# A change to a kernel

A Trainium2 kernel in raw Bass. Each change is traced through the code before it is run; then its result is given, and at the end why.

## The inputs

From the reference program:

~~~python
D_MODEL = 2048
BATCH = 1
SEQ = 256
DEPTH = 2
DEC_BATCH = 1
DEC_SEQ = 64
PAST_LEN = 256
CHUNK = 64
N_A = (DEPTH + 1) // 2
N_C = DEPTH // 2
EPS = 1e-6
RET_HEADS = 8
RET_DK = 128
RET_DV = 128
RET_WIDTH = RET_HEADS * RET_DV
POOL_WINDOWS = (2, 4, 8, 16)
POOL_GROUPS = 4
POOL_WIDTH = D_MODEL // 2
POOL_GROUP_DIM = POOL_WIDTH // POOL_GROUPS
POOL_BUF = max(POOL_WINDOWS) - 1
IN_A = 2 * RET_HEADS * RET_DK + 2 * RET_WIDTH + POOL_WIDTH
ML_HEADS = 8
ML_DK = 128
ML_DV = 256
ML_QK = ML_HEADS * ML_DK
ML_V = ML_HEADS * ML_DV
ML_CONV = 4
IN_C = 2 * ML_QK + 2 * ML_V + 2 * ML_HEADS
D_FF = 5632
FFN_CONV = 3
kernel_name = 'streaming_retention_pool_mlstm_convffn'
_drawn_inputs = setup_inputs
def setup_inputs(seed: int = 0) -> dict:
    key = jax.random.key(seed)
    ks = iter(jax.random.split(key, 40))
    nrm = lambda shape, scale: scale * jax.random.normal(next(ks), shape, jnp.float32)
    return {
        'x_prompt': nrm((BATCH, SEQ, D_MODEL), 1.0),
        'x_sample': nrm((DEC_BATCH, DEC_SEQ, D_MODEL), 1.0),
        'state_ret': nrm((N_A, DEC_BATCH, RET_HEADS, RET_DK, RET_DV), 0.3),
        'cache_pool': nrm((N_A, DEC_BATCH, POOL_BUF, POOL_WIDTH), 1.0),
        'state_mlstm_C': nrm((N_C, DEC_BATCH, ML_HEADS, ML_DK, ML_DV), 0.3),
        'state_mlstm_n': nrm((N_C, DEC_BATCH, ML_HEADS, ML_DK), 0.3),
        'state_mlstm_m': nrm((N_C, DEC_BATCH, ML_HEADS), 1.0),
        'cache_mlstm_conv': nrm((N_C, DEC_BATCH, ML_CONV - 1, 2 * ML_QK), 1.0),
        'cache_ffn_conv': nrm((DEPTH, DEC_BATCH, FFN_CONV - 1, D_FF), 1.0),
        'norm_mix': 1.0 + nrm((DEPTH, D_MODEL), 0.02),
        'norm_ffn': 1.0 + nrm((DEPTH, D_MODEL), 0.02),
        'norm_final': 1.0 + nrm((D_MODEL,), 0.02),
        'w_in_a': nrm((N_A, D_MODEL, IN_A), D_MODEL ** -0.5),
        'w_pool': nrm((N_A, POOL_GROUPS, POOL_GROUP_DIM, POOL_GROUP_DIM), POOL_GROUP_DIM ** -0.5),
        'pool_scale': 1.0 + nrm((N_A, POOL_WIDTH), 0.1),
        'w_out_a': nrm((N_A, RET_WIDTH + POOL_WIDTH, D_MODEL), (RET_WIDTH + POOL_WIDTH) ** -0.5),
        'w_in_c': nrm((N_C, D_MODEL, IN_C), D_MODEL ** -0.5),
        'conv_c_w': nrm((N_C, ML_CONV, 2 * ML_QK), 0.5),
        'conv_c_b': nrm((N_C, 2 * ML_QK), 0.01),
        'b_i': nrm((N_C, ML_HEADS), 0.1),
        'b_f': jnp.linspace(3.0, 6.0, ML_HEADS, dtype=jnp.float32)[None, :] + nrm((N_C, ML_HEADS), 0.1),
        'ml_norm': 1.0 + nrm((N_C, ML_V), 0.02),
        'w_out_c': nrm((N_C, ML_V, D_MODEL), ML_V ** -0.5),
        'w_up': nrm((DEPTH, D_MODEL, D_FF), D_MODEL ** -0.5),
        'w_gate': nrm((DEPTH, D_MODEL, D_FF), D_MODEL ** -0.5),
        'ffn_conv_w': nrm((DEPTH, FFN_CONV, D_FF), 0.6),
        'ffn_conv_b': nrm((DEPTH, D_FF), 0.01),
        'w_down': nrm((DEPTH, D_FF, D_MODEL), D_FF ** -0.5),
    }
def setup_inputs(seed=0):
    import zlib
    import numpy as np
    out = dict(_drawn_inputs(seed))
    spreads = {}
    factors = {'norm_final': 2.91, 'ml_norm': 7.11, 'ffn_conv_b': 7.157}
    for name, (base, spread) in spreads.items():
        noise = np.random.default_rng([zlib.crc32(name.encode()), seed]).standard_normal(out[name].shape)
        drawn = base * np.exp(spread * noise) if base else spread * noise
        out[name] = __import__('jax').numpy.asarray(drawn.astype(out[name].dtype))
    for name, factor in factors.items():
        out[name] = (out[name] * factor).astype(out[name].dtype)
    return out
~~~

## The kernel

This version passes the check below. Parts that the changes do not touch are left out, as marked.

~~~python
from contextlib import ExitStack, contextmanager
import numpy as np
import concourse.bass as bass
from concourse import mybir
F32 = mybir.dt.float32
F32R = mybir.dt.float32r
ALU = mybir.AluOpType
ACT = mybir.ActivationFunctionType
P = 128
D_MODEL, SEQ, DEC_SEQ, PAST_LEN = 2048, 256, 64, 256
T = SEQ + DEC_SEQ
HEADS, DK = 8, 128
# ... lines 13 to 22 left out
WIDE_LO = 512 - T
# ... lines 24 to 47 left out
        self.at, self.width = {}, 0
    def add(self, name, width):
        self.at[name] = (self.width, width)
# ... lines 51 to 54 left out
for name, width in (("mix0", KT), ("mix1", KT), ("ffn0", KT), ("ffn1", KT), ("final", KT), ("pool_scale", 8),
# ... lines 56 to 65 left out
class Count:
    def __init__(self, sem):
        self.sem, self.base, self.n, self.i, self.per = sem, 0, 0, None, 0
    def inc(self, ins):
        ins.then_inc(self.sem, 1)
        self.n += 1
    def value(self):
        known = self.base + self.n
        return known if self.i is None else self.i * self.per + known
@contextmanager
def counted(engine, trips, per):
    for c, k in per:
        assert c.i is None
        c.base, c.n = c.base + c.n, 0
    with engine.Fori(0, trips) as i:
        for c, k in per:
            c.i, c.per = i, k
        yield i
    for c, k in per:
        assert c.n == k, (c.sem, c.n, k)
        c.base, c.n, c.i, c.per = c.base + k * trips, 0, None, 0
class Unit:
# ... lines 88 to 91 left out
    def plus(self, k):
        return Unit(self.first + k, self.i, self.per)
    def number(self, add=0):
        return self.first + add if self.i is None else self.i * self.per + (self.first + add)
    def turn(self, scale, add):
        known = self.first // RING * scale + add
        return known if self.i is None else self.i * (self.per // RING * scale) + known
# ... lines 99 to 101 left out
def trunk_kernel(nc, x_in, weights, w_pool_in, cols_in, consts_in, ret_tables_in, ret_state_in, ml_state_in,
                 y_out, ret_out, pool_out, c_out, m_out, conv_out, ffn_out, m_scratch):
    with ExitStack() as ctx:
# ... lines 105 to 114 left out
        rt = sb("rt", T)
# ... lines 116 to 129 left out
        EXT = POOL_BUF + SEQ + POOL_BUF + DEC_SEQ
# ... lines 131 to 149 left out
        QE = 3 + SEQ + 3 + DEC_SEQ
# ... lines 151 to 171 left out
        GE = 2 + SEQ + 2 + DEC_SEQ
        GW = GE - 2
        g_ext = piece(2 * GE, restart=True)
        g_conv, g_act = piece(2 * GW), piece(2 * GW)
        up = piece(2 * T)
# ... lines 177 to 182 stand in the diff
        def z_tile(t):
            return z.rearrange("p (h k t) -> p h k t", h=2, k=KT)[:, :, t, :]
        def two(ap, width=T):
            return ap.rearrange("p (m t) -> p m t", m=2)
        def tile(ap, t):
            return ap[:, bass.ds(t * T, T)]
        def tiles(ap, t):
            return ap[:, bass.ds(t * T, 2 * T)]
        def high(ap, t):
            return ap[:, bass.ds(t * 2 * T, T)]
        def low(ap, t):
            return ap[:, bass.ds(t * 2 * T + T, T)]
        def highs(ap, t):
            return two(ap[:, bass.ds(t * 2 * T, 4 * T)], 2 * T)[:, :, 0:T]
        def lows(ap, t):
            return two(ap[:, bass.ds(t * 2 * T, 4 * T)], 2 * T)[:, :, T:2 * T]
        def col(name, i=0, at=0):
            return cols[:, bass.ds(i + (COL[name] + at), 1)]
# ... lines 201 to 206 left out
        ab = ctx.enter_context(nc.psum_tensor("ab", [P, 4, 512], F32))
# ... lines 208 to 211 left out
        def lows_of(b):
            return gb[:, 2 * b:2 * b + 2, T:T + WIDE_LO]
        left_bank = ab[:, 1, :].rearrange("p (u c) -> p u c", u=2)
        def both(ap):
            return ap.unsqueeze(1).to_broadcast([P, 2, T])
        def sems(text):
            return [sem(name) for name in text.split()]
# ... lines 219 to 221 left out
        zeros_ready, first_a_hi, first_w_hi, first_a, first_w = sems(
            "zeros_ready first_a_hi first_w_hi first_a first_w")
        mix_loaded, cols_loaded, con_loaded, w_pool_loaded, ret_table_loaded, ret_s0_loaded, c_loaded = sems(
            "mix_loaded cols_loaded con_loaded w_pool_loaded ret_table_loaded ret_s0_loaded c_loaded")
        ret_stored, c_stored, y_stored, rows_stored = sems("ret_stored c_stored y_stored rows_stored")
        hi_ready, lo_ready, unit_used, pair_taken = sems("hi_ready lo_ready unit_used pair_taken")
        a_hi_ready, a_ready, sq_done, pool_step = sems("a_hi_ready a_ready sq_done pool_step")
        norm_sum, norm_std, rt_ready = sems("norm_sum norm_std rt_ready")
        first_squares, first_sum, last_added, last_squares, z_ready, rt_half = sems(
            "first_squares first_sum last_added last_squares z_ready rt_half")
        dve_step, = sems("dve_step")
        qk_raw, qk_ready, ret_intra, v_tok_ready, ret_state, mix_ready = sems(
            "qk_raw qk_ready ret_intra v_tok_ready ret_state mix_ready")
        ret_scores, v_turned, ret_summed, ret_sq_sum = sems("ret_scores v_turned ret_summed ret_sq_sum")
        gate_tanh, ret_sq, ret_std, mix_hi = sems("gate_tanh ret_sq ret_std mix_hi")
        b_ready, = sems("b_ready")
        pooled_ready, pool_summed, pool_hi = sems("pooled_ready pool_summed pool_hi")
        conv_ready, up_ready, f_ready, gelu_ready, up_hi = sems("conv_ready up_ready f_ready gelu_ready up_hi")
        gates_dve, gates_act, gates_turned, gates_tok = sems(
            "gates_dve gates_act gates_turned gates_tok")
        rows_in_dram, m_loaded = sems("rows_in_dram m_loaded")
        qk_conv, qk_tanh_ready, qk_silu, late_ready, iw_ready, dw_ready, ml_intra, vm_tok_ready = sems(
            "qk_conv qk_tanh_ready qk_silu late_ready iw_ready dw_ready ml_intra vm_tok_ready")
        ml_scores, vm_turned, ml_summed, num_sq_ready, ml_state, ml_var, ml_std, ml_rs = sems(
            "ml_scores vm_turned ml_summed num_sq_ready ml_state ml_var ml_std ml_rs")
# ... lines 247 to 254 stand in the diff
                down_unit, down_pair = unit0 + 4 * k, pair0 + k
                out.append((f, k, unit0, pair0, down_unit, down_pair))
                unit0, pair0, f = down_unit + KT // UM * (k // UK), down_pair + KT // UM, f + k
            return out
        block = ctx.enter_context(nc.Block())
        @block.sync
        def _(sp):
            def load(u):
                if u.i is not None or u.first >= RING:
                    sp.wait_ge(lo_ready, u.number(1 - RING))
                sp.dma_start(raw[:, u.slot * UW:(u.slot + 1) * UW],
                             weights[bass.ds(u.number(), 1)].rearrange("o p n -> p (o n)"))\
# ... lines 267 to 271 left out
            def head_row(array, h):
                return array[bass.ds(h, 1)].rearrange("o p n -> p (o n)")
# ... lines 274 to 317 left out
            def load_m(h):
                sp.dma_start(m_b, m_scratch[bass.ds(h, 1)].to_broadcast([P, TP])).then_inc(m_loaded, 16)
            def ml_load(h, j, i=None):
                load(Unit(U_ML + GATE_UNITS + 12 + j) if i is None else Unit(U_ML + GATE_UNITS + 24 + j, i, 12))
                if j == 2 and i is None:
# ... lines 323 to 343 left out
            sp.wait_ge(f_ready, FT)
# ... lines 345 to 353 left out
        def _(pool):
            step = Count(pool_step)
            def add_square(t, sem_, at):
# ... lines 357 to 359 left out
                step.inc(nc.gpsimd.tensor_tensor(sq_one[:], tile(x, t), tile(x, t), ALU.mult))
                pool.wait_ge(pool_step, step.value())
                step.inc(nc.gpsimd.tensor_tensor(sq_sum[:], sq_sum[:], sq_one[:], ALU.add))
            def squares(norm, pair, pairs=KT // 2):
                if norm > 1:
                    pool.wait_ge(norm_sum, norm)
                step.inc(nc.gpsimd.memset(sq_sum[:], 0.0))
                with counted(pool, pairs, [(step, 4)]) as i:
# ... lines 368 to 376 left out
        def _(pe):
            def unit(u, kg, groups, act, b, taken=None, outs=UM):
                pe.wait_ge(lo_ready, u.number(1))
                if kg == 0 and taken is not None:
# ... lines 381 to 390 left out
            def left_of(u, q, quads, act):
                for k in range(UK):
                    t = (q * UK + k) * 2 * T + T + WIDE_LO
                    w = w_hi[:, u.slot * UW:(u.slot + 2) * UW].rearrange("p (u k c) -> p u k c", u=2, k=UK)
                    last = nc.tensor.matmul(left_bank, act[:, t:t + P], w[:, :, k, :], start=q == k == 0,
                                            stop=q == quads - 1 and k == UK - 1)
# ... lines 397 to 408 stand in the diff
                    for m in range(UM):
                        for k in range(UK):
                            at, t = u.plus(p).slot * UW + (k * UM + m) * P, (q * UK + k) * 2 * T
                            nc.tensor.matmul(gb[:, 2 * p + m, :], w_hi[:, at:at + P], act[:, t:t + 512],
                                             start=q == k == 0, stop=False)
                def low_weights(p):
                    pe.wait_ge(lo_ready, u.number(p + 1))
                    for m in range(UM):
                        for k in range(UK):
                            at, t = u.plus(p).slot * UW + (k * UM + m) * P, (q * UK + k) * 2 * T
                            last = nc.tensor.matmul(bank(p, m), w_lo[:, at:at + P], act[:, t:t + T],
                                                    start=False, stop=final and k == UK - 1)
                    last.then_inc(unit_used, 1)
                if apart and final:
                    for p in range(2):
                        high_weights(p)
                        low_weights(p)
# ... lines 426 to 431 stand in the diff
                return nc.tensor.matmul(out, lhs, rhs, start=start, stop=stop)
            def first_norm():
                pe.wait_ge(con_loaded, 16)
                pe.wait_ge(first_sum, 1)
                small(ab[:, 0, 0:T], ones, first_sq[:, 0:T]).then_inc(norm_sum, 1)
# ... lines 437 to 439 left out
            def turn(out, src, width, parts=P):
                return nc.tensor.transpose(out, src, ident[0:parts, 0:parts])
# ... lines 442 to 495 left out
            def first_unit():
                for k in range(UK):
# ... lines 498 to 503 left out
                    else:
                        pe.wait_ge(a_ready, k // 2 + 1)
# ... lines 506 to 514 left out
            for kg in range(1, 4):
                pe.wait_ge(a_ready, 2 * kg + 2)
# ... lines 517 to 556 left out
            def before_a(kg):
                pe.wait_ge(b_ready, 4 * kg + 4)
            out_pairs(U_OUTA, PR_OUTA, after_a, before_a)
            def ffn(unit0, pair0, k_norm, a_base, f_base, group, last=False):
                for n, (f, k, u0, p0, down_u, down_p) in enumerate(ffn_blocks(unit0, pair0)):
# ... lines 562 to 568 stand in the diff
                        done = 1
                    with pe.Fori(0, k // 2 - done) as i:
                        for q in range(4):
                            wide_quad(Unit(u0 + 8 * done + 2 * q, i, 8), q, 4, a, i * 2 + (p0 + 2 * done - 1),
                                      i + (group + done))
# ... lines 574 to 580 stand in the diff
                            for q in range(4):
                                wide_quad(Unit(down_u + 8 + 2 * q, i, 8), q, 4, b, i * 2 + (down_p + 1), i + (group + 1))
                    else:
                        for g in range(1, 4):
                            for q in range(quads):
                                wide_quad(Unit(down_u + 2 * (quads * g + q)), q, quads, b, down_p + 2 * g - 1,
                                          group + g, last and g == 3)
                    group += 4
            ffn(U_FFN0, PR_FFN0, 1, 8, 0, 0)
            def gate_unit(g):
                u = Unit(U_GATES + g)
                pe.wait_ge(lo_ready, u.number(1))
# ... lines 593 to 643 left out
            for j in range(4):
                pe.wait_ge(a_ready, 16 + 2 * j + 2)
# ... lines 646 to 695 left out
        def _(act):
            def split(u):
# ... lines 698 to 700 left out
                if u.i is not None or u.first >= RING:
                    act.wait_ge(unit_used, u.number(1 - RING))
                at = u.slot * UW
                nc.scalar.activation(w_hi[:, at:at + UW], raw[:, at:at + UW], ACT.Copy).then_inc(hi_ready, 1)
            def a_upper(p, weight, sem_, at):
                act.wait_ge(sem_, at)
                act.wait_ge(mix_loaded if weight == "mix0" else cols_loaded, 16)
                for m in range(2):
                    last = nc.scalar.activation(high(a, p * 2 + m), tile(x, p * 2 + m), ACT.Copy,
# ... lines 710 to 718 left out
            def ret_squares(h):
                act.wait_ge(ret_summed, h + 1)
                nc.scalar.activation(mix, ab[:, 3, 0:T], ACT.Copy)
# ... lines 722 to 726 left out
            def ret_mix(h):
                act.wait_ge(mix_ready, h + 1)
                act.wait_ge(cols_loaded, 16)
                nc.scalar.activation(high(b, h), mix, ACT.Copy).then_inc(mix_hi, 1)
# ... lines 731 to 739 left out
            def pool_upper(j):
                act.wait_ge(pool_summed, j + 1)
                for m in range(2):
                    last = nc.scalar.activation(high(b, HEADS + 2 * j + m), ab[:, 2 + m, 0:T], ACT.Copy,
                                                scale=col("pool_scale", 0, 2 * (POOL_GROUPS - 1 - j) + m))
                last.then_inc(pool_hi, 1)
            def first_part(k):
                act.wait_ge(x_loaded[min(k, 2)], 16)
                nc.scalar.activation(high(a, k), tile(x, k), ACT.Copy, scale=col("mix0", k))\
# ... lines 749 to 751 left out
                nc.scalar.activation(w_hi[:, at], raw[:, at], ACT.Copy)\
                    .then_inc(first_w_hi if k < UK - 1 else hi_ready, 1)
# ... lines 754 to 810 left out
            def ffn_upper(g, t):
                act.wait_ge(up_ready, g + 1)
                act.wait_ge(cols_loaded, 16)
                nc.scalar.activation(highs(b, t), two(up), ACT.Copy).then_inc(up_hi, 1)
            def z_of(p):
                for m in range(2):
# ... lines 817 to 826 stand in the diff
                    for j in range(8):
                        split(Unit(u0 + AHEAD + j))
                        if j == 1 and n == 0:
# ... lines 830 to 837 stand in the diff
                            if j == 1:
# ... lines 839 to 846 stand in the diff
                    for j in range(2 * quads):
                        split(Unit(down_u + AHEAD + j))
                        if j == 1:
# ... lines 850 to 864 stand in the diff
                                split(Unit(down_u + AHEAD + 2 * quads * m + j))
                                if j in (1, 2):
                                    done = 2 * m - 3 + j
                                    if next_weight:
                                        a_upper(done, next_weight, pair_taken, down_p + done + 1)
# ... lines 870 to 877 stand in the diff
                else:
                    act.wait_ge(pair_taken, down_p + KT // UM - 1)
                    z_of(KT // UM - 2)
            ffn(U_FFN0, PR_FFN0, 1, 0, "ffn0", "mix1", 0)
            H8 = slice(0, HEADS)
# ... lines 883 to 912 left out
            def ml_h(h):
                act.wait_ge(ml_rs, h + 1)
                for n in range(3):
                    last = nc.scalar.activation(h_n[:, n * ML_DV:(n + 1) * ML_DV], ab[:, n, 0:ML_DV], ACT.Copy,
# ... lines 917 to 921 left out
            def ml_upper(h):
                act.wait_ge(ml_y, h + 1)
                act.wait_ge(cols_loaded, 16)
                for m in range(2):
                    last = nc.scalar.activation(high(b, h * 2 + m), o_z[:, m * T:(m + 1) * T], ACT.Copy,
# ... lines 927 to 982 left out
        def _(dve):
            step = Count(dve_step)
            V = nc.vector
            def own():
                dve.wait_ge(dve_step, step.value())
            def split(u):
                if not u.exists:
                    return
                dve.wait_ge(hi_ready, u.number(1))
                at = u.slot * UW
                if u.i is None and U_GATES <= u.first < U_GATES + GATE_UNITS:
# ... lines 994 to 998 left out
            def a_lower(p, weight, ready):
# ... lines 1000 to 1004 left out
                last.then_inc(a_ready, 1)
            def norm(k):
                dve.wait_ge(norm_std, k + 1)
                V.reciprocal(rt[:], std[:]).then_inc(rt_ready, 1)
# ... lines 1009 to 1027 stand in the diff
                step.inc(V.tensor_tensor(two(tiles(x, p * 2)), banks(b), two(tiles(x, p * 2)), ALU.add))
                own()
                V.tensor_tensor(two(tiles(x, p * 2))[:, :, 0:WIDE_LO], lows_of(b),
                                two(tiles(x, p * 2))[:, :, 0:WIDE_LO], ALU.add).then_inc(pair_taken, 1)
                dve.wait_ge(pair_taken, taken)
            def add_to_x(p, b, units, taken):
                used(units)
# ... lines 1035 to 1037 left out
            half = slice(0, P // 2), slice(P // 2, P)
            def ret_rotated(h, units, cos, sin):
                used(units)
                for dst, swap, m in ((q_t, q_swap, 0), (k_t, k_swap, 1)):
                    V.tensor_tensor(dst, bank(0, m), cos, ALU.mult)
                    V.tensor_tensor(swap[half[0], :], bank(0, m)[half[1], :], sin[half[1], :], ALU.mult)
                    last = V.tensor_tensor(swap[half[1], :], bank(0, m)[half[0], :], sin[half[0], :], ALU.mult)
                last.then_inc(pair_taken, 1)
                dve.wait_ge(pair_taken, h * 2 + 1)
            def ret_qk(h, units):
                ret_rotated(h, units, cos_r, sin_r)
# ... lines 1049 to 1055 left out
            def first_qk_scaled():
                dve.wait_ge(qk_raw, 1)
                V.tensor_tensor(q_t, q_t, rt[:], ALU.mult)
                V.tensor_tensor(k_t, k_t, rt[:], ALU.mult).then_inc(qk_ready, 1)
                dve.wait_ge(qk_ready, 1)
            def ret_weigh(h):
# ... lines 1062 to 1067 left out
                for n in range(3):
                    V.tensor_scalar(k_tok[:, n * P:(n + 1) * P], ab[:, 0, n * P:(n + 1) * P],
                                    con[:, bass.ds(h + (CON["kdec"] + n * HEADS), 1)], None, ALU.mult)
                V.tensor_tensor(q_dec, q_t[:, SEQ:T], ret_table[:, SEQ:RET_TABLE], ALU.mult).then_inc(ret_intra, 1)
            def ret_tail(h, j, stored=True):
                if j == 0:
                    used(h * 8 + 8)
                    V.tensor_tensor(v_t, bank(1, 0), rt[:], ALU.mult)
                    V.tensor_tensor(z_g, bank(1, 1), rt[:], ALU.mult).then_inc(pair_taken, 1)
# ... lines 1077 to 1082 left out
                if j == 3:
# ... lines 1084 to 1087 left out
                    V.scalar_tensor_tensor(s_new[:, RET_DV:2 * RET_DV], ret_s0,
                                           con[:, bass.ds(h + CON["gamma_l"], 1)], ab[:, 0, P:2 * P],
                                           ALU.mult, ALU.add).then_inc(ret_state, 1)
                if j == 6:
                    dve.wait_ge(v_tok_ready, h + 1)
                    dve.wait_ge(ret_std, h + 1)
                    step.inc(V.tensor_tensor(mix, mix, gate, ALU.mult))
                    step.inc(V.reciprocal(o_rs, o_std))
                    own()
# ... lines 1097 to 1102 left out
            def pool_steps(j, units):
                used(units)
# ... lines 1105 to 1108 left out
                ext, dst, other = two(pool_ext, EXT), two(pool_a, EXT), two(pool_b, EXT)
                s0 = POOL_BUF + SEQ + POOL_BUF
                src = banks(b)
# ... lines 1112 to 1114 left out
                V.tensor_tensor(ext[:, :, POOL_BUF:POOL_BUF + SEQ], src[:, :, 0:SEQ], both(rt[:])[:, :, 0:SEQ],
                                ALU.mult)
                V.tensor_tensor(ext[:, :, s0:EXT], src[:, :, SEQ:T], both(rt[:])[:, :, SEQ:T], ALU.mult)\
# ... lines 1118 to 1123 left out
                src, width = ext, EXT
                for level in range(j + 1):
                    shift = 1 << level
                    width -= shift
                    step.inc(V.tensor_tensor(dst[:, :, 0:width], src[:, :, shift:shift + width],
                                             src[:, :, 0:width], ALU.add))
                    own()
                    src, dst, other = dst, other, dst
# ... lines 1132 to 1134 left out
                step.inc(V.tensor_tensor(src[:, :, p0:p0 + 16], src[:, :, p0:p0 + 16],
                                         fix.unsqueeze(1).to_broadcast([P, 2, 16]), ALU.mult))
                own()
                V.scalar_tensor_tensor(two(pooled)[:, :, 0:SEQ], src[:, :, p0:p0 + SEQ], 1.0 / w,
                                       ext[:, :, POOL_BUF:POOL_BUF + SEQ], ALU.mult, ALU.subtract)
                V.scalar_tensor_tensor(two(pooled)[:, :, SEQ:T], src[:, :, d0:d0 + DEC_SEQ], 1.0 / w,
# ... lines 1141 to 1147 left out
            def first_part(k):
# ... lines 1149 to 1152 left out
                V.scalar_tensor_tensor(low(a, k), tile(x, k), col("mix0", k), high(a, k).bitcast(F32),
                                       ALU.mult, ALU.subtract).then_inc(a_ready if k % 2 else first_a, 1)
                if k < UK - 1:
                    dve.wait_ge(first_w_hi, k + 1)
                else:
                    dve.wait_ge(hi_ready, 1)
# ... lines 1159 to 1176 left out
            step.inc(V.tensor_tensor(first_sq[:, 0:w], first_sq[:, 0:w], first_sq[:, w:2 * w], ALU.add))
            own()
# ... lines 1179 to 1181 left out
            for w in (4 * T, 2 * T):
                step.inc(V.tensor_tensor(first_sq[:, 0:w], first_sq[:, 0:w], first_sq[:, w:2 * w], ALU.add))
                own()
            V.tensor_tensor(first_sq[:, 0:T], first_sq[:, 0:T], first_sq[:, T:2 * T], ALU.add).then_inc(first_sum, 1)
            split(Unit(10))
            for j in range(8):
                split(Unit(8 + AHEAD + j))
                if j == 0:
# ... lines 1190 to 1193 left out
                    V.tensor_tensor(cos_r, con[:, CON["cos"]:CON["cos"] + T], rt[:], ALU.mult)
                    step.inc(V.tensor_tensor(sin_r, con[:, CON["sin"]:CON["sin"] + T], rt[:], ALU.mult))
# ... lines 1196 to 1203 left out
                if j == 5:
                    own()
# ... lines 1206 to 1211 left out
            with counted(dve, HEADS - 2, [(step, 2)]) as i:
# ... lines 1213 to 1226 left out
            def out_pairs(unit0, pair0, weight, a_base, before, extra):
# ... lines 1228 to 1231 left out
                with dve.Fori(0, 3) as i:
                    for p in range(2):
                        for kg in range(4):
# ... lines 1235 to 1237 left out
                            if kg == 2:
                                a_lower(i * 2 + p, weight, i * 2 + (a_base + 1 + p))
                for kg in range(4):
# ... lines 1241 to 1243 left out
                    if kg == 2:
                        a_lower(6, weight, a_base + 7)
            def extra_a(kg):
                if kg == 0:
                    pool_steps(3, U_POOL + 16)
# ... lines 1249 to 1259 stand in the diff
                                cols[:, bass.ds(t * 2 + COL[f"ffn_hist{layer}"], 4)]
                                .rearrange("p (m t) -> p m t", m=2), 1.0, None, ALU.mult)
                used(units)
                r = both(rt[:])
                V.tensor_tensor(two(low_gate)[:, :, 0:WIDE_LO], lows_of(0), r[:, :, 0:WIDE_LO], ALU.mult)
                V.tensor_tensor(ext[:, :, 2:2 + SEQ], banks(0)[:, :, 0:SEQ], r[:, :, 0:SEQ], ALU.mult)
                V.tensor_tensor(ext[:, :, s0:GE], banks(0)[:, :, SEQ:T], r[:, :, SEQ:T], ALU.mult)\
                    .then_inc(pair_taken, 1)
            def ffn_conv(layer, t, g):
                dve.wait_ge(gate_scaled, g + 1)
                ext, conv = two(g_ext, GE), two(g_conv, GW)
                rows = ffn_rows[:, bass.ds(t * 4 + layer * FT * 4, 8)].rearrange("p (m g t) -> p m g t", m=2, g=2)
                for n in range(FFN_CONV):
                    for m in range(2):
                        w = col(f"ffn_w{layer}", t * 3, m * FFN_CONV + n)
                        if n == 0:
                            ins = V.tensor_scalar(conv[:, m, :], ext[:, m, 0:GW], w, col(f"ffn_b{layer}", t, m),
                                                  ALU.mult, ALU.add)
                        else:
                            if m == 0:
                                own()
                            ins = V.scalar_tensor_tensor(conv[:, m, :], ext[:, m, n:n + GW], w, conv[:, m, :],
                                                         ALU.mult, ALU.add)
                    if n < FFN_CONV - 1:
                        step.inc(ins)
                        src = ext[:, :, SEQ:SEQ + 2] if n == 0 else ext[:, :, GE - 2:GE]
                        V.tensor_scalar(rows[:, :, n, :], src, 1.0, None, ALU.mult)
                ins.then_inc(conv_ready, 1)
            def ffn_up(units, taken):
                used(units)
                r, ext, s0 = both(rt[:]), two(g_ext, GE), 2 + SEQ + 2
                V.tensor_tensor(two(low_up)[:, :, 0:WIDE_LO], lows_of(1), r[:, :, 0:WIDE_LO], ALU.mult)
# ... lines 1292 to 1295 left out
                V.tensor_tensor(ext[:, :, s0:GE], ext[:, :, s0:GE], lo[:, :, SEQ:T], ALU.add).then_inc(gate_scaled, 1)
                step.inc(V.tensor_tensor(up, up, low_up, ALU.add))
            def ffn_product(g):
                dve.wait_ge(gelu_ready, g + 1)
                own()
# ... lines 1301 to 1304 left out
            def ffn_lower(g, t):
                dve.wait_ge(up_hi, g + 1)
                V.tensor_tensor(lows(b, t), two(up), highs(b, t).bitcast(F32), ALU.subtract).then_inc(f_ready, 1)
            def ffn(layer, unit0, pair0, k_norm, g0, weight, next_weight, a_base, group):
                V.memset(two(g_ext, GE)[:, :, 0:2], 0.0)
                for n, (f, k, u0, p0, down_u, down_p) in enumerate(ffn_blocks(unit0, pair0)):
                    g = g0 + f // 2
                    for j in range(8):
                        if j == 0 and n == 0:
                            add_to_x(KT // UM - 1, 1, u0, p0)
                        elif j == 0:
# ... lines 1316 to 1324 stand in the diff
                            a_lower(KT // UM - 1, weight, a_base)
                        if j == 3 and n == 0:
                            norm(k_norm)
                    with counted(dve, k // 2 - 1, [(step, 3)]) as i:
                        for j in range(8):
                            if j == 0:
# ... lines 1331 to 1341 stand in the diff
                                ffn_conv(layer, i * 2 + f, i + g)
                            if j == 1:
                                ffn_product(i + g)
# ... lines 1345 to 1386 stand in the diff
                                if j in (2, 3) and next_weight:
                                    a_lower(2 * m - 4 + j, next_weight, a_base + 2 * m - 3 + j)
                    group += 4
            ffn(0, U_FFN0, PR_FFN0, 1, 0, "ffn0", "mix1", 16, 0)
            H8 = slice(0, HEADS)
            C_S = 0.25 * DK ** -0.5
            ends = slice(SEQ - 1, T, DEC_SEQ)
            def gates(j):
                if j == 0:
                    used(U_GATES + GATE_UNITS)
                    V.tensor_tensor(g_i[H8, :], ab[H8, 1, 0:T], rt[H8, :], ALU.mult)
                    V.tensor_tensor(g_u[H8, :], ab[64:64 + HEADS, 1, 0:T], rt[64:64 + HEADS, :], ALU.mult)
                    V.tensor_tensor(g_f[H8, :], ab[32:32 + HEADS, 1, 0:T], rt[32:32 + HEADS, :], ALU.mult)
                    step.inc(V.tensor_tensor(g_l[H8, :], ab[96:96 + HEADS, 1, 0:T], rt[96:96 + HEADS, :], ALU.mult))
                    own()
                    V.scalar_tensor_tensor(g_i[H8, :], g_i[H8, :], cols[H8, COL["b_i"]:COL["b_i"] + 1], g_u[H8, :],
                                           ALU.add, ALU.add)
                    step.inc(V.scalar_tensor_tensor(g_f[H8, :], g_f[H8, :], cols[H8, COL["b_f"]:COL["b_f"] + 1],
                                                    g_l[H8, :], ALU.add, ALU.add))
                    own()
                    V.scalar_tensor_tensor(g_e[H8, :], g_f[H8, :], -1.0, g_f[H8, :], ALU.mult, ALU.max)\
                        .then_inc(gates_dve, 1)
                if j == 1:
# ... lines 1410 to 1413 left out
                    step.inc(V.reciprocal(g_e[H8, :], g_b[H8, :]))
                    own()
                    step.inc(V.tensor_tensor(g_u[H8, :], g_u[H8, :], g_e[H8, :], ALU.mult))
                if j == 2:
                    dve.wait_ge(gates_act, 2)
                    own()
                    step.inc(V.tensor_tensor(g_l[H8, :], g_l[H8, :], g_u[H8, :], ALU.subtract))
                    own()
                    step.inc(V.scalar_tensor_tensor(g_f[H8, :], g_f[H8, :], 0.0, g_l[H8, :], ALU.min,
                                                    ALU.subtract))
                    own()
# ... lines 1425 to 1427 left out
                    step.inc(ins)
                    own()
                    step.inc(V.tensor_tensor(g_pair[H8, 0:T], g_i[H8, :], g_b[H8, :], ALU.subtract))
                    own()
                    V.tensor_tensor_scan(g_rows[H8, 0:SEQ], g_pair[H8, 0:SEQ], g_pair[H8, 0:SEQ], 0.0,
                                         ALU.max, ALU.max)
                    step.inc(V.tensor_tensor_scan(g_rows[H8, SEQ:T], g_pair[H8, SEQ:T], g_pair[H8, SEQ:T],
                                                  cols[H8, COL["m0"]:COL["m0"] + 1], ALU.max, ALU.max))
                    own()
# ... lines 1437 to 1444 left out
            def ml_qk(h, units, b):
                used(units)
                ext, z = two(qk_ext, QE), qk
                s0 = 3 + SEQ + 3
                V.tensor_scalar(ext[:, :, 3 + SEQ:s0], cols[:, bass.ds(h * 6 + COL["conv_hist"], 6)]
                                .rearrange("p (m t) -> p m t", m=2), 1.0, None, ALU.mult)
                V.tensor_tensor(ext[:, :, 3:3 + SEQ], banks(b)[:, :, 0:SEQ], both(rt[:])[:, :, 0:SEQ], ALU.mult)
                V.tensor_tensor(ext[:, :, s0:QE], banks(b)[:, :, SEQ:T], both(rt[:])[:, :, SEQ:T], ALU.mult)\
                    .then_inc(pair_taken, 1)
                dve.wait_ge(pair_taken, h * 3 + (PR_ML + 1))
                rows = conv_rows[:, bass.ds(h * 12, 12)].rearrange("p (m g t) -> p m g t", m=2, g=2)
                for n in range(ML_CONV):
                    for m in range(2):
# ... lines 1458 to 1461 left out
                        else:
                            if m == 0:
                                own()
                            ins = V.scalar_tensor_tensor(z[:, m, :], ext[:, m, n:n + QW], w, z[:, m, :],
                                                         ALU.mult, ALU.add)
                    if n < ML_CONV - 1:
                        step.inc(ins)
                    if n < 2:
                        src = ext[:, :, SEQ:SEQ + 3] if n == 0 else ext[:, :, QE - 3:QE]
                        V.tensor_scalar(rows[:, :, n, :], src, 1.0, None, ALU.mult)
# ... lines 1472 to 1476 left out
            def gate_of(n, h, at=0):
                return g_tok[:, bass.ds(h + (n * P + at), 1)]
            def ml_late(h):
                dve.wait_ge(m_loaded, h * 16 + 16)
                for n, (dst, src, t) in enumerate(((0, 0, SEQ), (SEQ, P, P), (TP, SEQ, P))):
                    last = V.scalar_tensor_tensor(late_x[:, dst:dst + t], m_b[:, src:src + t], gate_of(n, h),
# ... lines 1483 to 1493 left out
            def ml_v(h, units, b):
                used(units)
                V.tensor_tensor(two(vm_pad, TP)[:, :, 0:T], banks(b), both(rt[:]), ALU.mult).then_inc(pair_taken, 1)
# ... lines 1497 to 1512 left out
            def ml_var_of(h):
                den = ab[:, 0:3, ML_DV:VW]
                step.inc(V.scalar_tensor_tensor(floor_.unsqueeze(2), den, -1.0,
                                                blocks(g_tok, P)[:, :, bass.ds(h + 64, 1)], ALU.mult, ALU.max))
                own()
                step.inc(V.tensor_tensor(floor_.unsqueeze(2), floor_.unsqueeze(2), den, ALU.max))
                own()
                step.inc(V.scalar_tensor_tensor(floor_sq, floor_, EPS, floor_, ALU.mult, ALU.mult))
                step.inc(V.tensor_reduce(m_std, blocks(num_sq, ML_DV), mybir.AxisListType.X, ALU.add))
                own()
                step.inc(V.scalar_tensor_tensor(m_std, m_std, 1.0 / ML_DV, floor_sq, ALU.mult, ALU.add))
                own()
# ... lines 1525 to 1528 left out
            def ml_o(h, units, b):
                used(units)
                V.tensor_tensor(two(o_z), banks(b), both(rt[:]), ALU.mult).then_inc(pair_taken, 1)
# ... lines 1532 to 1638 left out
            for tokens in range(2):
                at = slice(tokens * HALF, (tokens + 1) * HALF)
                V.reciprocal(rt[:, at], std[:, at]).then_inc(rt_half, 1)
                dve.wait_ge(rt_half, tokens + 1)
# ... lines 1643 to 1655 left out
        at, width = CON.at[name]
# ... lines 1657 to 1707 left out
    for layer, at in ((0, U_FFN0), (1, U_FFN1)):
# ... lines 1709 to 1730 left out
        at, width = COL.at[name]
        cols[0:rows, at:at + width] = v.reshape(rows, width)
    for layer in range(2):
# ... lines 1734 to 1779 left out
~~~

## The check

Each version is built for the chip and then run in the instruction-level simulator with its race detector on. The run must end, and the outputs must be finite and agree with the reference within bounds. A version can fail by a data race, a semaphore race, a deadlock, NaN or inf, wrong values, a read of memory that it has not written, or a refusal by the build. The simulator fills memory that was never written with NaN and refuses most reads of bytes that still belong to an earlier tile. The race detector takes semaphore waits and drains, with what follows from them, as order. Queue order serves between TensorE's matmuls and transposes, except in the row-tile case below; on another engine it does not order a compute instruction's write after an earlier compute instruction's read, whatever the distance. It also counts as data races, when nothing orders them, two engines on one PSUM bank and 32-partition quadrant, reads included; two matmuls from different row tiles of one tiling mode into one bank and quadrant; and two Pool instructions in which different Q7 cores both read or both write the same 16 partitions, the cores being counted from each operand's start partition. A wait on an engine's compute instruction covers its earlier compute instructions. Most reads of SBUF or PSUM bytes last written under another tensor's name are refused, padding included.

## Change 1, to the kernel above

~~~diff
--- before.py
+++ after.py
@@ -177,6 +177,7 @@
         low_both = piece(4 * T)
         low_gate, low_up = low_both[:, 0:2 * T], low_both[:, 2 * T:4 * T]
         left, left_t = piece(4 * P), piece(4 * P)
+        left_blocks, left_t_blocks = (v.rearrange("p (m b t) -> p m b t", m=4, b=4) for v in (left, left_t))
         sq_last, z = piece(2 * T), piece(KT * T)
         def y_piece(ap, g):
             return ap[:, g * KT // 2 * HALF:(g + 1) * KT // 2 * HALF]
@@ -247,8 +248,8 @@
         h_ready, h_turned, o_tanh_ready, ml_y, ml_y_hi, ml_b_ready = sems(
             "h_ready h_turned o_tanh_ready ml_y ml_y_hi ml_b_ready")
         y_ready, = sems("y_ready")
-        gate_scaled, left_summed, left_saved, left_turned = sems(
-            "gate_scaled left_summed left_saved left_turned")
+        gate_scaled, left_summed, left_turned, left_placed, left_added = sems(
+            "gate_scaled left_summed left_turned left_placed left_added")
         def ffn_blocks(unit0, pair0):
             out, f = [], 0
             for k in BLOCKS:
@@ -397,12 +398,17 @@
                 return last
             def wide_quad(u, q, quads, act, taken, group, apart=False):
                 final = q == quads - 1
-                pe.wait_ge(hi_ready, u.number(2))
                 if q == 0:
-                    pe.wait_ge(left_saved, group)
-                last = left_of(u, q, quads, act)
-                if final:
-                    last.then_inc(left_summed, 1)
+                    pe.wait_ge(hi_ready, u.number(2))
+                    pe.wait_ge(left_turned, group)
+                    left_of(u, 0, quads, act)
+                def next_left():
+                    if final:
+                        return
+                    pe.wait_ge(hi_ready, u.number(4))
+                    last = left_of(u.plus(2), q + 1, quads, act)
+                    if q + 1 == quads - 1:
+                        last.then_inc(left_summed, 1)
                 def high_weights(p):
                     if q == 0:
                         pe.wait_ge(pair_taken, taken + p)
@@ -426,6 +432,7 @@
                     return
                 for p in range(2):
                     high_weights(p)
+                next_left()
                 for p in range(2):
                     low_weights(p)
             def small(out, lhs, rhs, start=True, stop=True):
@@ -562,7 +569,7 @@
                     done = 0
                     if n == 0:
                         for q in range(4):
-                            pe.wait_ge(a_ready, a_base + 2 * q + 2)
+                            pe.wait_ge(a_ready, a_base + min(2 * q + 4, 8))
                             wide_quad(Unit(u0 + 2 * q), q, 4, a, p0 - 1, group)
                             if q == 1:
                                 norm(k_norm)
@@ -574,7 +581,7 @@
                     group += k // 2
                     quads = k // UK
                     for q in range(quads):
-                        pe.wait_ge(f_ready, f_base + f // 2 + 2 * q + 2)
+                        pe.wait_ge(f_ready, f_base + f // 2 + min(2 * q + 4, 2 * quads))
                         wide_quad(Unit(down_u + 2 * q), q, quads, b, down_p - 1, group)
                     if quads == 4:
                         with pe.Fori(0, 3) as i:
@@ -817,10 +824,15 @@
                     last = nc.scalar.activation(z_tile(p * 2 + m), two(tile(x, p * 2 + m), HALF), ACT.Copy,
                                                 scale=col("final", p * 2, m))
                 last.then_inc(z_ready, 1)
-            def save_left(group):
-                act.wait_ge(left_summed, group + 1)
-                act.wait_ge(left_turned, group)
-                nc.scalar.activation(left, ab[:, 1, :], ACT.Copy).then_inc(left_saved, 1)
+            def place_left(group, half):
+                act.wait_ge(left_turned, group + 1)
+                if half == 0:
+                    act.wait_ge(left_added, group)
+                for tokens in (2 * half, 2 * half + 1):
+                    for feats in range(4):
+                        last = nc.scalar.activation(left_t_blocks[feats * 32:(feats + 1) * 32, :, tokens, :],
+                                                    left_blocks[tokens * 32:(tokens + 1) * 32, :, feats, :], ACT.Copy)
+                last.then_inc(left_placed, 1)
             def ffn(unit0, pair0, k_norm, g0, weight, next_weight, group):
                 for n, (f, k, u0, p0, down_u, down_p) in enumerate(ffn_blocks(unit0, pair0)):
                     g = g0 + f // 2
@@ -830,8 +842,8 @@
                             a_upper(KT // UM - 1, weight, pair_taken, p0)
                         if j == 3 and n == 0:
                             norm(k_norm)
-                        if j == 6:
-                            save_left(group)
+                        if j in (4, 5):
+                            place_left(group, j - 4)
                     with act.Fori(0, k // 2 - 1) as i:
                         for j in range(8):
                             split(Unit(u0 + AHEAD + 8 + j, i, 8))
@@ -839,8 +851,8 @@
                                 ffn_gelu(i + g)
                             if j == 2:
                                 ffn_upper(i + g, i * 2)
-                            if j == 6:
-                                save_left(i + (group + 1))
+                            if j in (4, 5):
+                                place_left(i + (group + 1), j - 4)
                     group += k // 2
                     quads = k // UK
                     final = n == len(BLOCKS) - 1
@@ -850,15 +862,15 @@
                             ffn_gelu(g + k // 2 - 1)
                         if j == 2:
                             ffn_upper(g + k // 2 - 1, k - 2)
-                        if j == 2 * quads - 2:
-                            save_left(group)
+                        if j in (2 * quads - 4, 2 * quads - 3):
+                            place_left(group, j - 2 * quads + 4)
                     if quads == 4:
                         assert not final
                         with act.Fori(0, 3) as i:
                             for j in range(8):
                                 split(Unit(down_u + AHEAD + 8 + j, i, 8))
-                                if j == 6:
-                                    save_left(i + (group + 1))
+                                if j in (4, 5):
+                                    place_left(i + (group + 1), j - 4)
                     else:
                         for m in range(1, 4):
                             for j in range(2 * quads):
@@ -870,8 +882,8 @@
                                     else:
                                         act.wait_ge(pair_taken, down_p + done + 1)
                                         z_of(done)
-                                if j == 2 * quads - 2:
-                                    save_left(group + m)
+                                if j in (2 * quads - 4, 2 * quads - 3):
+                                    place_left(group + m, j - 2 * quads + 4)
                     group += 4
                 if next_weight:
                     a_upper(KT // UM - 2, next_weight, pair_taken, down_p + KT // UM - 1)
@@ -1009,19 +1021,15 @@
                 dve.wait_ge(rt_ready, k + 1)
             def used(u_last):
                 dve.wait_ge(unit_used, u_last)
-            def turn_left(group, p=None):
-                dve.wait_ge(left_saved, group + 1)
-                own()
-                src, dst = (v.rearrange("p (m b t) -> p m b t", m=4, b=4) for v in (left, left_t))
-                for tokens in range(4):
-                    for feats in range(4):
-                        last = V.transpose(dst[feats * 32:(feats + 1) * 32, :, tokens, :],
-                                           src[tokens * 32:(tokens + 1) * 32, :, feats, :])
-                last.then_inc(left_turned, 1)
-                dve.wait_ge(left_turned, group + 1)
-                if p is not None:
-                    at = x[:, bass.ds(p * 2 * T, 4 * T)].rearrange("p (m t) -> p m t", m=4)[:, :, WIDE_LO:T]
-                    step.inc(V.tensor_tensor(at, at, left_t.rearrange("p (m t) -> p m t", m=4), ALU.add))
+            def turn_left(group):
+                dve.wait_ge(left_summed, group + 1)
+                dve.wait_ge(left_placed, group * 2)
+                V.transpose(left, ab[:, 1, :]).then_inc(left_turned, 1)
+            def left_to_x(group, p):
+                dve.wait_ge(left_placed, group * 2 + 2)
+                at = x[:, bass.ds(p * 2 * T, 4 * T)].rearrange("p (m t) -> p m t", m=4)[:, :, WIDE_LO:T]
+                V.tensor_tensor(at, at, left_t.rearrange("p (m t) -> p m t", m=4), ALU.add).then_inc(left_added, 1)
+                dve.wait_ge(left_added, group + 1)
             def add_wide_to_x(p, b, units, taken):
                 own()
                 used(units)
@@ -1249,11 +1257,13 @@
                 if kg == 2:
                     pool_lower(3)
             out_pairs(U_OUTA, PR_OUTA, "ffn0", 8, lambda kg: None, extra_a)
-            def ffn_gate(layer, t, units):
+            def ffn_gate(layer, t, units, group):
                 own()
+                dve.wait_ge(left_placed, group * 2 + 2)
                 V.tensor_tensor(low_both.rearrange("p (m t) -> p m t", m=4)[:, :, WIDE_LO:T],
                                 left_t.rearrange("p (m t) -> p m t", m=4),
-                                rt[:, WIDE_LO:T].unsqueeze(1).to_broadcast([P, 4, P]), ALU.mult)
+                                rt[:, WIDE_LO:T].unsqueeze(1).to_broadcast([P, 4, P]), ALU.mult)\
+                    .then_inc(left_added, 1)
                 ext = two(g_ext, GE)
                 s0 = 2 + SEQ + 2
                 V.tensor_scalar(ext[:, :, 2 + SEQ:s0],
@@ -1316,9 +1326,9 @@
                             add_wide_to_x(KT // UM - 1, 1, u0, p0)
                             split(Unit(u0 + AHEAD - 1))
                         if j == 7:
-                            ffn_gate(layer, f, u0 + 7)
+                            ffn_gate(layer, f, u0 + 7, group)
                             continue
-                        if j == 6:
+                        if j == 5:
                             turn_left(group)
                         split(Unit(u0 + AHEAD + j))
                         if j == 2 and n == 0:
@@ -1331,11 +1341,11 @@
                                 ffn_up(i * 8 + (u0 + 8), i * 2 + (p0 + 2))
                                 split(Unit(u0 + AHEAD + 7, i, 8))
                             if j == 7:
-                                ffn_gate(layer, i * 2 + (f + 2), i * 8 + (u0 + 15))
+                                ffn_gate(layer, i * 2 + (f + 2), i * 8 + (u0 + 15), i + (group + 1))
                                 continue
                             if j == 3:
                                 ffn_lower(i + g, i * 2)
-                            if j == 6:
+                            if j == 5:
                                 turn_left(i + (group + 1))
                             split(Unit(u0 + AHEAD + 8 + j, i, 8))
                             if j == 0:
@@ -1345,42 +1355,46 @@
                     group += k // 2
                     quads = k // UK
                     for j in range(2 * quads):
-                        if j == 2 * quads - 2:
-                            turn_left(group, 0)
+                        if j == 3:
+                            ffn_lower(g + k // 2 - 1, k - 2)
+                        if j == 2 * quads - 3:
+                            turn_left(group)
+                        if j == 2 * quads - 1:
+                            left_to_x(group, 0)
                         if j == 0:
                             ffn_up(down_u, down_p)
                             split(Unit(down_u + AHEAD - 1))
                         if j == 2 * quads - 1:
                             add_wide_to_x(0, 0, down_u + 2 * quads - 1, down_p + 1)
                             continue
-                        if j == 3:
-                            ffn_lower(g + k // 2 - 1, k - 2)
                         split(Unit(down_u + AHEAD + j))
                         if j == 0:
                             ffn_conv(layer, f + k - 2, g + k // 2 - 1)
                         if j == 1:
                             ffn_product(g + k // 2 - 1)
                     if quads == 4:
-                        with counted(dve, 3, [(step, 3)]) as i:
+                        with counted(dve, 3, [(step, 2)]) as i:
                             for j in range(8):
                                 if j == 0:
                                     add_wide_to_x(i * 2 + 1, 1, i * 8 + (down_u + 8), i * 2 + (down_p + 2))
                                     split(Unit(down_u + AHEAD + 7, i, 8))
                                 if j == 7:
+                                    left_to_x(i + (group + 1), i * 2 + 2)
                                     add_wide_to_x(i * 2 + 2, 0, i * 8 + (down_u + 15), i * 2 + (down_p + 3))
                                     continue
-                                if j == 6:
-                                    turn_left(i + (group + 1), i * 2 + 2)
+                                if j == 5:
+                                    turn_left(i + (group + 1))
                                 split(Unit(down_u + AHEAD + 8 + j, i, 8))
                     else:
                         for m in range(1, 4):
                             for j in range(2 * quads):
-                                if j == 2 * quads - 2:
-                                    turn_left(group + m, 2 * m)
+                                if j == 2 * quads - 3:
+                                    turn_left(group + m)
                                 if j == 0:
                                     add_wide_to_x(2 * m - 1, 1, down_u + 2 * quads * m, down_p + 2 * m)
                                     split(Unit(down_u + AHEAD + 2 * quads * m - 1))
                                 if j == 2 * quads - 1:
+                                    left_to_x(group + m, 2 * m)
                                     add_wide_to_x(2 * m, 0, down_u + 2 * quads * (m + 1) - 1, down_p + 2 * m + 1)
                                     continue
                                 split(Unit(down_u + AHEAD + 2 * quads * m + j))
~~~

### Trace

1. Hunks in order.
   - Views `left_blocks`, `left_t_blocks` of the SBUF pieces `left`, `left_t`.
   - `left_saved` goes; `left_placed` and `left_added` come.
   - `wide_quad` issues the left product one quad ahead into `ab` bank 1.
   - The `a_ready` and `f_ready` waits rise to `min(2*q + 4, ...)`.
   - On ACT, `save_left` becomes `place_left`, 8 copies per half, at two places per group.
   - On DVE, `turn_left` is one transpose out of PSUM, and `left_to_x` is new.
   - `ffn_gate` gains `group`, a wait and an increment; `turn_left` moves to an earlier j.
   - `ffn_lower` moves up in the down loop, and `counted` goes from 3 to 2.

2. Does the layout still give a full transpose? `V.transpose(left, ab[:, 1, :])` covers [128, 512]. The Trainium skill's VectorE page says DVE transposes independent 32x32 blocks. So left[tok*32+f, m*128+feats*32+t] = bank[tok*32+t, m*128+feats*32+f]. The ACT copy moves `left_blocks[tokens*32.., :, feats, :]` to `left_t_blocks[feats*32.., :, tokens, :]`, so left_t[feats*32+f, m*128+tok*32+t] holds that same value. Two halves of tokens {0,1} and {2,3} times 4 feats make 16 blocks, so all of `left_t` is written. The old code made the same map.

3. Operand legality. The transpose is fp32 with one PSUM input and an SBUF output. Each ACT copy takes [32, 4, 32], with partitions in dim 0 starting at 0, 32, 64 or 96 on either side. The old `V.transpose` ran on those same slices with differing starts. Whether the builder takes a 512-wide fp32 transpose from PSUM is not printed; no printed rule forbids it.

4. The left accumulation, quads = 4. Q0 waits `hi_ready` u+2 and `left_turned >= group`, then issues left for q=0 with `start` at k=0. `next_left` in Q0, Q1, Q2 issues q=1, 2, 3 from `u.plus(2)` after `u.number(4)`. For q=3, `stop` is set and `left_summed` goes up. In Q3 `final` returns. Each q appears once, in order, into bank 1, while the other products go to `gb`. Does a later quad lack its `hi_ready` wait? The previous quad's `number(4)` covers units u+2 and u+3. The `apart and final` path skips `next_left`, which would have returned anyway.

5. Are the activations ready a quad early? A quad uses UK tiles. KT//UM = 8 pairs over 4 quads is 2 pairs per quad, so quad q+1 needs pairs through 2q+4, capped at 8 or 2*quads. Both new waits say that. Units u+2, u+3 cannot be overwritten meanwhile, since ACT's `split` waits on `unit_used`, which counts them only in their own `low_weights`.

6. Counting per group G. `left_summed` G+1 (PE) leads to `left_turned` G+1 (DVE), then `left_placed` 2G+1 and 2G+2 (ACT), then `left_added` G+1 (DVE).
   - `left` is overwritten only after `left_placed >= 2G`, both halves of group G-1.
   - `left_t` is overwritten only after `left_added >= G`; half 1 follows that wait on ACT.
   - DVE reads `left_t` after `group * 2 + 2`.
   - PE rewrites bank 1 after `left_turned >= G`.

   G=0 waits on zeros. In the gate loop the index is `i + (group + 1)` in all three engines. After `group += k // 2`, the down pass gives one `left_to_x` for each of its 4 groups. So `left_added` has exactly one increment per group.

7. Step counts. In the quads = 4 loop `add_wide_to_x` runs twice with one `step.inc` each, and `left_to_x` uses `left_added`; 2 is right. The gate loop's `turn_left` had no `step` (p was None), so its 3 stands.

8. Removed `own()` and removed wait in `turn_left`: is some later write now unordered? `ffn_gate` still begins with `own()`, then waits `left_placed`, which ACT gives after `left_turned`, an increment on a DVE instruction that follows the conv and product. Its rewrite of `ext` is therefore behind them. `left_to_x` ends with `dve.wait_ge(left_added, group + 1)` before `add_wide_to_x` touches x. Its x tiles 4m to 4m+3 were last written by an `add_wide_to_x` that waits on `pair_taken`; in the last block ACT reads only pairs 2m-2 and 2m-1 during m. No overlap.

9. Deadlock, gate group. `split(Unit(10))` before `8 + AHEAD + j` suggests AHEAD = 3; the tightest ring is taken as 4. ACT at j=4 has split unit u0+7 before `place_left`, needing `unit_used` u0+4, which is Q1 finished. Q2's `next_left` needs hi u0+8, now present, so `left_summed` arrives. DVE at j=5 has lo through u0+7 and turns before it splits u0+8, whose hi comes from ACT after half 0. ACT at j=5 needs unit u0+4 used, and its lo exists. Half 1 follows, then DVE at j=7 finds `left_placed` full and `used(u0 + 7)` reachable. The circle stays open.

10. Deadlock, first block. PE's Q2 now waits a_base+8, which comes from `a_lower(KT//UM - 1)` before DVE's `j == 3` norm. That needs lo through u0+5 and `unit_used` u0+2, met by Q0. Q1 waits a_base+6. PE's norm comes after Q1, whose `next_left` needs hi of u0+5, split by ACT at j=2, ahead of ACT's norm at j=3. It closes.

11. Deadlock, down group with quads = 3. Q1 waits all 6 pairs, the last of them from DVE's `ffn_lower` at j=3. Only 2 units are used by then. ACT at j=2 splits down_u+5, needing `unit_used` down_u+2: met. Then `ffn_upper` runs before `place_left` half 0, so `up_hi` arrives. DVE at j=3 runs `ffn_lower` first and `turn_left` second; the reversed order would wait on `left_summed` that Q1 could not give. The new order has `ffn_lower` on top. Q1 then issues left for q=2 with hi down_u+6 present, and DVE proceeds. With quads = 4 the last pair also comes at j=3, before Q2 needs 8.

12. The m = 1..3 loops at quads = 3: ACT at j=2 does `a_upper(2m-1)` or `z_of`, waiting down_p+2m, given by DVE at j=0, and only then `place_left`. DVE's turn at j=3 precedes `a_lower`, whose `a_upper` is already issued. This closes.

13. Bank 1 after the FFN: the gates write `ab` bank 1 later, behind a DVE that has passed its last `turn_left`. The left-out lines there are not visible.

14. Weighing. No fault was found. The riskiest access is ACT's write of `left_t` against DVE's readers, closed by `act.wait_ge(left_added, group)` and `group * 2 + 2`. The remaining risk is an unseen ring size or block list, or the wide PSUM transpose in the builder. The forecast is that the version passes.

Verdict before the run: it passes the check (chance of passing: 84 in 100).

### Result

The version passed the check.

## Why change 1 passed

A near version deadlocked:

~~~text
DeadlockException: Deadlock detected!
simulate(): machine quiescent with 40 timeline(s) still parked — deadlock:
  core 0 I-12331: parked on SemWait { wait: SyncWait { sync_type: semaphore, id: 200, ant_name: Some("left_summed"), wait_mode: sem_ge_imm, wait_value: Some(31), wait_reg: None }, receive_overhead_ns: 11 }
  core 0 I-14708: parked on SemWait { wait: SyncWait { sync_type: semaphore, id: 130, ant_name: Some("lo_ready"), wait_mode: sem_ge_reg, wait_value: None, wait_reg: Some("SP_tmp_314") }, receive_overhead_ns: 0 }
[cut]
~~~

From that version to this one:

~~~diff
--- before.py
+++ after.py
@@ -1356,4 +1356,6 @@
                     quads = k // UK
                     for j in range(2 * quads):
+                        if j == 3:
+                            ffn_lower(g + k // 2 - 1, k - 2)
                         if j == 2 * quads - 3:
                             turn_left(group)
@@ -1366,6 +1368,4 @@
                             add_wide_to_x(0, 0, down_u + 2 * quads - 1, down_p + 1)
                             continue
-                        if j == 3:
-                            ffn_lower(g + k // 2 - 1, k - 2)
                         split(Unit(down_u + AHEAD + j))
                         if j == 0:
~~~

The tightest place is the last block's first down group. The assert `assert not final` keeps quads = 4 out of that block, and the 5632/128 = 44 tiles then fit 16, 16, 12 (`BLOCKS` itself is left out), which gives that block quads = 3 and 6 pairs. PE's Q1 waits `f_ready` for `min(2*q + 4, 2 * quads)` = 6 pairs, because its `next_left` issues quad 2, and that product raises `left_summed`. The sixth pair comes from DVE's `ffn_lower(g + k // 2 - 1, k - 2)` at j = 3, and `turn_left` falls at `2 * quads - 3` = 3 as well. The change places `ffn_lower` first in the queue, so the circle stays open.

The near version had `turn_left` first. DVE waited for `left_summed`, PE for `f_ready`, and the increment sat behind DVE's own wait. The message fits: groups run 8 + 4 + 8 + 4 + 6 = 30, so this group is 30 and waits for 31, the value printed. The parked `lo_ready` wait is likely the weight loader behind it. With quads = 4, j is 5 against 3, so those groups did not stall.

The Trainium skill's PSUM page calls the VectorE queue strict FIFO: an engine stopped at a wait issues nothing later on its queue.

The trace in hindsight. The forecast was right. Step 11 decided it: it recounted the 6 pairs, saw both calls at j = 3, and stated that "the reversed order would wait on `left_summed` that Q1 could not give", which the near version's run shows.

Step 6 is false in "the index is `i + (group + 1)` in all three engines": PE has `i + (group + done)`, with `done` 1 only for n = 0 and otherwise 0. The groups still match. Step 8 is false for the first block in "were last written by an `add_wide_to_x`": there `left_to_x` runs before any `add_wide_to_x` on its tiles, and tiles 14 and 15 were last written by `add_to_x(KT // UM - 1, 1, u0, p0)`.

Step 9 assumed a ring of 4, which is set in left-out lines and which step 11's slot count also needs; step 13 rested on left-out lines.

The pass settles, for the build and simulator, step 3's doubt about the wide fp32 transpose from PSUM. Nothing here was run on a chip.

To carry over. When a change issues a matmul one quad ahead and raises its activation wait, check on each block size that the call producing the last awaited pair stands in its engine's queue before that engine's wait on the matmul's result.
